# A change to a kernel

A Trainium2 kernel in raw Bass. Each change is traced through the code before it is run; then its result is given, and at the end why.

## The inputs

From the reference program:

~~~python
D_MODEL = 1024
BATCH = 1
SEQ = 512
DEPTH = 2
N_MIXERS = 2
BLOCK_Q = 128
EPS = 1e-6
FOX_HEADS = 16
FOX_HEAD_DIM = D_MODEL // FOX_HEADS
FOX_IN = 3 * D_MODEL + FOX_HEADS
FORGET_BIAS_INIT = 3.0
MLA_HEADS = 16
MLA_Q_RANK = 384
MLA_KV_RANK = 256
MLA_NOPE_DIM = 64
MLA_ROPE_DIM = 32
MLA_V_DIM = 64
MLA_QK_DIM = MLA_NOPE_DIM + MLA_ROPE_DIM
MLA_IN = MLA_Q_RANK + MLA_KV_RANK + MLA_ROPE_DIM
ROPE_THETA = 10000.0
N_GROUPS = 4
EXPERTS_PER_GROUP = 4
N_EXPERTS = N_GROUPS * EXPERTS_PER_GROUP
TOP_K_IN_GROUP = 2
D_EXPERT = 256
N_FOX_LAYERS = (DEPTH + 1) // 2
N_MLA_LAYERS = DEPTH // 2
DEPTH_2 = 1
CHUNK = 64
MIX_WIDTH = D_MODEL
CONV_WIDTH = MIX_WIDTH // 2
CONV_KSIZE = 31
RW_WIDTH = MIX_WIDTH - CONV_WIDTH
RW_HEAD_DIM = 64
RW_HEADS = RW_WIDTH // RW_HEAD_DIM
LORA_W = 64
LORA_A = 64
LORA_G = 128
RW_PROJ = 3 * RW_WIDTH + LORA_W + LORA_A + LORA_G
IN_PROJ = 2 * CONV_WIDTH + RW_PROJ
PEER_HEADS = 8
PEER_NKEYS = 128
PEER_TOPK = 16
PEER_QDIM = 256
LN_EPS = 1e-5
def setup_inputs(seed=0):
    out = dict(first_inputs(seed))
    for name, value in second_inputs(seed + 1).items():
        if name != "x":
            out[name + "_2"] = value
    return out
def setup_inputs(seed=0):
    import zlib
    import numpy as np
    out = dict(_drawn_inputs(seed))
    spreads = {}
    factors = {'b_ada': 3.082,
     'mix_norm': 7.409,
     'ffn_norm': 3.352,
     'fox_q_norm': 7.809,
     'fox_k_norm': 8.0,
     'mla_q_lat_norm': 8.0,
     'mla_kv_lat_norm': 8.0,
     'mla_q_norm': 8.0,
     'mla_k_norm': 8.0,
     'moe_b_grp': 8.0,
     'moe_b_rt': 8.0,
     'cond_b_2': 5.15,
     'conv_b_2': 8.0,
     'conv_ln_g_2': 55.103,
     'conv_ln_b_2': 200.0,
     'rw_w2_2': 38.852,
     'rw_a0_2': 8.0,
     'rw_kk_2': 61.047,
     'rw_ka_2': 35.507,
     'rw_rk_2': 4.498,
     'rw_lnx_g_2': 64.0,
     'rw_lnx_b_2': 200.0,
     'ln1_b_2': 2.804,
     'ln2_b_2': 2.781}
    for name, (base, spread) in spreads.items():
        noise = np.random.default_rng([zlib.crc32(name.encode()), seed]).standard_normal(out[name].shape)
        drawn = base * np.exp(spread * noise) if base else spread * noise
        out[name] = __import__('jax').numpy.asarray(drawn.astype(out[name].dtype))
    for name, factor in factors.items():
        out[name] = (out[name] * factor).astype(out[name].dtype)
    return out
~~~

## The kernel

This version passes the check below. Parts that the changes do not touch are left out, as marked.

~~~python
import math
from collections import namedtuple
from contextlib import ExitStack, contextmanager
import numpy as np
import concourse.bass as bass
from concourse import mybir
F32 = mybir.dt.float32
F32R = mybir.dt.float32r
BF16 = mybir.dt.bfloat16
I32 = mybir.dt.int32
U32 = mybir.dt.uint32
ACT = mybir.ActivationFunctionType
ALU = mybir.AluOpType
AX = mybir.AxisListType.X
P = 128
SEQ = 512
TILES = SEQ // P
D = 1024
KD = D // P
# ... lines 20 to 35 left out
    before = None
    def __init__(self, nc, name):
        self.nc, self.name, self.ctx, self.sem_ctx, self.sems = nc, name, ExitStack(), ExitStack(), []
    def sb(self, name, shape, dtype=F32):
        return self.ctx.enter_context(self.nc.sbuf_tensor(f"{self.name}_{name}", list(shape), dtype))
    def ps(self, name, shape, dtype=F32):
        return self.ctx.enter_context(self.nc.psum_tensor(f"{self.name}_{name}", list(shape), dtype))
    def sem(self, name):
        self.sems.append(self.sem_ctx.enter_context(self.nc.semaphore(f"{self.name}_{name}")))
        return self.sems[-1]
# ... lines 46 to 53 left out
                def _(pool):
                    for sem in Stage.before.sems:
                        pool.sem_clear(sem)
# ... lines 57 to 62 left out
        Stage.before = self
# ... lines 64 to 69 left out
        cls.before = None
class Chain:
    def __init__(self, eng, sem):
        self.eng, self.sem, self.n = eng, sem, 0
# ... lines 74 to 79 left out
    ORDER, SLOTS, SHIFT, SCALE = (2, 3, 0, 1, 4, 5), 3, 0, 1
    w_dram = a["w_ada0"]
# ... lines 82 to 85 left out
        acc, pt = s.ps("acc", [P, SLOTS, BANK]), s.ps("pt", [P, 2, KD, P])
# ... lines 87 to 90 left out
        mod = g.mod[:].rearrange("p j d -> p (j d)")
# ... lines 92 to 194 left out
    RING = 4
    def __init__(self, nc, s, g, w_dram, room, first, count, chunks, acc=None):
        self.nc, self.g, self.w_dram = nc, g, w_dram
        self.first, self.steps = first, KD * count
        self.ring, self.acc = room, s.sb("side_acc", [P, 2, D]) if acc is None else acc
# ... lines 200 to 218 left out
        rows = self.steps // KD
# ... lines 220 to 232 left out
        row, k, u = n // KD, n % KD, n % self.RING
        c = self.g.c_act[:, 0 if self.first + row < 9 else 1, k:k + 1]
        acc = self.acc[:, row % 2]
# ... lines 236 to 245 left out
    def __init__(self, nc, s, g, bias_dram, first, mod, banks, at=0, wide=False, sums=None, gain=None, gain_at=None):
        self.gain_dram, self.gain = gain, s.sb("late_gain", [P, D])[:] if gain is not None and gain_at is None else gain_at
        self.nc, self.g, self.first, self.mod, self.banks, self.at = nc, g, first, mod, banks, at
# ... lines 249 to 294 left out
        scale = self.mod[:, 1]
# ... lines 296 to 314 left out
        SLOTS = 2 if rows is None else TILES
# ... lines 316 to 411 left out
def pieces_of(w_dram, width, ks, keep=None, scale=None):
# ... lines 413 to 419 left out
        self.nc, self.g, self.kind, self.pieces, self.gated, self.width = nc, g, kind, pieces, s.gated, D // pieces
# ... lines 421 to 441 left out
    def load(self, sp, pieces=(0, 1)):
# ... lines 443 to 453 left out
        part = s.sb("part", [P, 2, pieces[0].width]) if gate is not None else None
        acc = s.ps("acc", [P, 2, TILES, BANK])
# ... lines 456 to 520 left out
                def round_(n, part=slice(None)):
                    act.wait_ge(w_in[n % 2], 16 * (n // 2) + 16)
                    if n >= 2:
                        act.wait_ge(summed, TILES * (n - 1))
                    nc.scalar.copy(of(w_hi, n)[:, part], of(raw, n)[:, part]).then_inc(w_rounded, 1)
# ... lines 526 to 585 left out
            def _(pool):
                for e in extras:
                    e.gpsimd(pool)
# ... lines 589 to 592 left out
        self.at = {n: m for m, n in enumerate(sorted(jobs))}
    def place(self, n):
        rows = self.jobs[n][0]
        _, tiles, heads, dk = rows.shape
# ... lines 597 to 611 left out
        self.first, self.last = first, last
# ... lines 613 to 630 left out
        self.nc, self.g, self.w_dram, self.b_dram, self.scratch, self.cum_q = nc, g, w_dram, b_dram, scratch, cum_q
        self.w, self.b = s.sb("gate_w", [P, KD, HEADS]), s.sb("gate_b", [HEADS, 1])
        self.logits, self.turned = acc[:HEADS, 1, 0], acc[:, 0, 0, :TILES * HEADS].rearrange("p (t h) -> p t h", h=HEADS)
        self.z, self.low, self.soft, self.ones, self.cum = room
        self.l_split, self.kept, self.chunks = l_split, kept, chunks
        self.gate_in, self.gate_summed, self.order, self.steps, self.stored, self.turn = (
            s.sem(x) for x in ("gate_in", "gate_summed", "gate_order", "gate_steps", "gate_stored", "gate_turn"))
# ... lines 638 to 688 left out
    AHEAD = 2
# ... lines 690 to 694 left out
        low, total, inv = s.sb("low", [P, 2]), s.sb("total", [P, TILES]), s.sb("inv", [P, 2])
# ... lines 696 to 699 left out
        copied, turned, kept = s.sem("copied"), s.sem("turned"), s.sem("kept")
# ... lines 701 to 724 left out
            def _(pool):
                with pool.Fori(0, HEADS) as h:
                    pool.wait_ge(turned, h + 1)
                    for to, jobs in ((qs, q_rows), (ks, k_rows)):
                        for columns, rows, inv in jobs:
                            nc.gpsimd.tensor_tensor(to[:, :, columns], rows(h), inv[:, :, bass.ds(h, 1)].to_broadcast(
                                [P, TILES, columns.stop - columns.start]), ALU.mult).then_inc(copied, 1)
# ... lines 732 to 880 left out
        best, best_at = s.sb("best", [P, TILES, 8]), s.sb("best_at", [P, TILES, 8], U32)
        group, is_group = s.sb("group", [P, TILES, 1]), s.sb("is_group", [P, TILES, GROUPS])
# ... lines 883 to 885 left out
        chosen = s.sb("chosen", [P, TILES, GROUPS, PER_GROUP])
# ... lines 887 to 891 left out
        more, upto, before = s.sb("more", [P, GROUPS]), s.sb("upto", [P, GROUPS]), s.sb("before", [P, GROUPS])
        past, owner = s.sb("past", [P, MORE, GROUPS]), s.sb("owner", [P, MORE])
        row = s.sb("row", [P, MORE, PER_GROUP])
        of_token = s.sb("of_token", [P, TILES, GROUPS])
        rank, base, full = s.sb("rank", [P, TILES]), s.sb("base", [P, TILES]), s.sb("full", [P, TILES])
        block_of, inner, place = s.sb("block_of", [P, TILES]), s.sb("inner", [P, TILES]), s.sb("place", [P, TILES])
# ... lines 898 to 908 left out
        iota = lambda n: g.iota[:, :n].unsqueeze(1).to_broadcast([P, TILES, n])
        with s.block() as block:
            @block.sync
            def _(sp):
                late.sync(sp, -1)
            @block.gpsimd
            def _(pool):
                late.gpsimd(pool)
                pool.wait_ge(rows_out, 16 * TILES)
                pool.wait_ge(kept, 1)
                for b in range(2):
                    pool.indirect_dma_start(rows[:, b], None, rows_dram,
                                            bass.IndirectOffsetOnAxis(ap=at.token[:, b:b + 1], axis=0)).then_inc(g.rows_in[b], 16)
# ... lines 922 to 1032 left out
    places = [g.hT[:, 2 * m:2 * m + 2].rearrange("p a (b n) -> p (a b) n", n=P) for m in range(4)]
    if extra is not None:
        places = places + [extra[:, m] for m in range(2)]
# ... lines 1036 to 1047 left out
        bent, bent_t = s.sb("bent", [P, 2, D_EXPERT]), s.sb("bent_t", [P, 2, FK, P])
# ... lines 1049 to 1052 left out
        low = s.ps("low", [P, HALVES, BANK])
# ... lines 1054 to 1056 left out
        gu_rounded, gu_split, lifted = s.sem("gu_rounded"), s.sem("gu_split"), s.sem("lifted")
# ... lines 1058 to 1197 left out
                def bend(n):
                    act.wait_ge(lifted, n + 1)
                    if n >= 2:
                        act.wait_ge(bent_turned, n - 1)
                    nc.scalar.activation(bent[:, n % 2], risen[:, n % 2, :D_EXPERT], ACT.Silu).then_inc(bent_done, 1)
# ... lines 1203 to 1277 left out
        loaded, order, ready, bent = s.sem("loaded"), s.sem("order"), s.sem("ready"), s.sem("bent")
# ... lines 1279 to 1282 left out
            def _(sp):
                sp.dma_start(columns[:], a["mla_lat"]).then_inc(loaded, 16)
                sp.dma_start(pos_i[:], a["positions"]).then_inc(loaded, 16)
                sp.dma_start(freq[:], a["freq"]).then_inc(loaded, 16)
                sp.dma_start(gains[:], a["mla_rope_gains"]).then_inc(loaded, 16)
                early_loads(sp)
            @block.tensor
            def _(pe):
                for c in range(kq + kkv):
                    if c >= 4:
                        pe.wait_ge(kept, c - 3)
                    for t in range(TILES):
                        last = nc.tensor.transpose(pt[:, c % 4, t], low[:, t, c * P:(c + 1) * P], g.ident[:])
                    last.then_inc(turned, 1)
# ... lines 1297 to 1356 left out
        heads = self.parts[:, n % 2].rearrange("p j h d -> p j (h d)")[:, :, :shape[1] * shape[2]]
        part = [heads[:, j].rearrange("p (a d) -> p a d", d=shape[2]) for j in range(4)]
# ... lines 1359 to 1380 left out
        self.nc, self.total, self.rope_square, self.at = nc, total, rope_square, at
# ... lines 1382 to 1404 left out
            def _(pe):
                for t in range(TILES):
                    if t >= 2:
                        pe.wait_ge(kept, t - 1)
                    for c in range(chunks):
                        last = nc.tensor.transpose(pt[:, t % 2, c], cols[:, c, t * P:(t + 1) * P], g.ident[:])
                    last.then_inc(done, 1)
            @block.scalar
            def _(act):
                for t in range(TILES):
                    act.wait_ge(done, t + 1)
                    nc.scalar.copy(keeps[t], pt[:, t % 2].rearrange("p c n -> p (c n)")).then_inc(kept, 1)
def hybrid_in(nc, g, name, w_in_dram, mu_dram, conv_w, conv_b, pT, out, raw, w_in, early):
    PAD, CONV_CHUNKS, SLOTS, RAWS = TAPS - 1, 2 * CC, 2, RAW_CHUNKS
# ... lines 1419 to 1427 left out
        bent = g.mod[:, 0:CC * SEQ // D].rearrange("p a (b n) -> p (a b) n", n=SEQ)
        acc = s.ps("acc", [P, SLOTS, BANK])
# ... lines 1430 to 1463 left out
                def round_(n):
                    act.wait_ge(w_in[n % RAWS], 16 * (n // RAWS) + 16)
                    if n >= CONV_CHUNKS + SLOTS:
                        act.wait_ge(summed, n - SLOTS + 1)
                    nc.scalar.copy(w_hi[:, n % SLOTS], raw[:, n % RAWS]).then_inc(w_rounded, 1)
# ... lines 1469 to 1499 left out
                def split(m):
                    slot, place = (CONV_CHUNKS + m) % SLOTS, (CONV_CHUNKS + m) % RAWS
                    dve.wait_ge(w_rounded, m + 1)
                    v.tensor_tensor(w_lo[:, slot], raw[:, place], w_hi[:, slot].bitcast(F32), ALU.subtract).then_inc(w_split, 1)
# ... lines 1504 to 1529 left out
    key = xm[:, K_AT:K_AT + RC]
    with Stage(nc, name) as s:
        col, w2a2, g2 = s.sb("col", [P, 5, RC]), g.mod[:, 0, :RW], g.mod[:, 0, RW:]
        of_head, to_head, heads = s.sb("of_head", [P, RC, RW_HEADS]), s.sb("to_head", [RW_HEADS, RC, P]), s.sb("heads", [P, 2])
        fresh, bent, less = g.mod[:, 1, :SEQ], g.mod[:, 1, SEQ:], s.sb("less", [P, RC])
# ... lines 1535 to 1541 left out
        turn, acc, sum_ = s.ps("turn", [P, 2, SEQ]), s.ps("acc", [P, 4, SEQ]), s.ps("sum", [P, SEQ])
        pairs = acc[:].rearrange("p a (u n) -> p (a u) n", n=P)
        loaded, turned, copied, bent_done, sent, taken = (s.sem(x) for x in ("loaded", "turned", "copied", "bent_done", "sent", "taken"))
        squared, summed, rooted, inverted, given, kept = (s.sem(x) for x in ("squared", "summed", "rooted", "inverted", "given", "kept"))
        gate_bent, less_done, lifted, scanned, grown, normal = (s.sem(x) for x in ("gate_bent", "less_done", "lifted", "scanned", "grown", "normal"))
        measured, ready, kappa_done, bonus_in, bonus_out = (s.sem(x) for x in ("measured", "ready", "kappa_done", "bonus_in", "bonus_out"))
        paired, pulled, found, times, back, zeroed, placed = (s.sem(x) for x in ("paired", "pulled", "found", "times", "back", "zeroed", "placed"))
# ... lines 1549 to 1560 left out
            def _(sp):
                for dst, src in ((w2a2, "w2a2"), (col, "rw_col"), (fresh, "fresh"), (of_head, "of_head"), (to_head, "to_head"),
                                 (g2, "rw_g2"), (heads, "heads")):
                    sp.dma_start(dst[:], a[src]).then_inc(loaded, 16)
            @block.gpsimd
            def _(pool):
                nc.gpsimd.memset(o.solved[:], 0.0).then_inc(zeroed, 1)
# ... lines 1568 to 1665 left out
                then = Chain(dve, s.sem("steps"))
# ... lines 1667 to 1727 left out
    rows, solved, gated = o.rows, o.solved, o.spare
# ... lines 1729 to 1748 left out
        acc, rest = s.ps("acc", [P, 2 * RC, RW_DIM]), s.ps("rest", [P, BANK])
# ... lines 1750 to 1753 left out
        gains_in, shifted, bent, measured, rooted = (s.sem(x) for x in ("gains_in", "shifted", "bent", "measured", "rooted"))
# ... lines 1755 to 1758 left out
            def _(sp):
                sp.dma_start(masks[:], a["masks"]).then_inc(loaded, 16)
                sp.dma_start(span[:], a["span"]).then_inc(loaded, 16)
                for dst, src in ((conv_gain, "conv_gain"), (conv_shift, "conv_shift"), (gain, "rw_gain"), (shift, "rw_shift")):
                    sp.dma_start(dst[:], a[src]).then_inc(gains_in, 16)
                early.load(sp, (0,))
                sp.wait_ge(state_done, UNITS)
                early.load(sp, (1,))
# ... lines 1767 to 1795 left out
                    nc.tensor.matmul(mid[:, m % 2, :RW_DIM], nef[:, m % 4, 0], rows["value"][:, t, cols[m]],
                                     start=True, stop=True).then_inc(nv_done, 1)
# ... lines 1798 to 2005 left out
            def _(sp):
                sp.dma_start(gain[:], g_dram).then_inc(loaded, 16)
                sp.dma_start(shift[:], b_dram).then_inc(loaded, 16)
                if rows_dram is not None:
                    for t in range(TILES):
                        sp.wait_ge(done, t + 1)
                        sp.dma_start(rows_dram[t * P:(t + 1) * P], g.x[:, t]).then_inc(stored, 16)
                    sp.wait_ge(stored, 16 * TILES)
            @block.scalar
            def _(act):
                act.wait_ge(ready, 1)
                nc.scalar.activation(root[:], rstd[:], ACT.Sqrt).then_inc(rooted, 1)
# ... lines 2018 to 2041 left out
def two_norms(nc, g, name, gain_dram, shift_dram, first, hi, lo):
    SHIFT, FACTOR = 0, 1
    with Stage(nc, name) as s:
# ... lines 2045 to 2053 left out
        with s.block() as block:
            @block.sync
            def _(sp):
                sp.dma_start(gain[:], gain_dram).then_inc(loaded, 16)
                sp.dma_start(shift[:], shift_dram).then_inc(loaded, 16)
            @block.gpsimd
            def _(pool):
                nc.gpsimd.memset(eps[:], LN_EPS).then_inc(set_, 1)
            @block.tensor
            def _(pe):
                for t in range(TILES):
                    pe.wait_ge(shifted, t + 1)
                    if t >= 2:
                        pe.wait_ge(left, 2 * (t - 1))
                    for k in range(KD):
                        last = nc.tensor.transpose(pt[:, t % 2, k], rows_of(t)[:, k * P:(k + 1) * P], g.ident[:])
                    last.then_inc(turned, 1)
            @block.scalar
            def _(act):
# ... lines 2073 to 2084 left out
                for t in range(TILES):
                    act.wait_ge(turned, t + 1)
                    for half in range(2):
                        ks = slice(half * KD // 2, (half + 1) * KD // 2)
                        nc.scalar.copy(hi[:, ks, t * P:(t + 1) * P], pt[:, t % 2, ks]).then_inc(rounded, 1)
            @block.vector
            def _(dve):
# ... lines 2092 to 2095 left out
                def split(t):
                    tokens = slice(t * P, (t + 1) * P)
                    for half in range(2):
                        ks = slice(half * KD // 2, (half + 1) * KD // 2)
                        dve.wait_ge(rounded, 2 * t + half + 1)
                        v.tensor_tensor(lo[:, ks, tokens], pt[:, t % 2, ks], hi[:, ks, tokens].bitcast(F32), ALU.subtract).then_inc(left, 1)
# ... lines 2102 to 2111 left out
                for t in range(TILES):
# ... lines 2113 to 2117 left out
                         v.scalar_tensor_tensor(rows_of(t), g.x[:, t], off[:, t:t + 1], g.mod[:, FACTOR], ALU.add, ALU.mult))
                    v.scalar_tensor_tensor(rows_of(t), rows_of(t), rstd2[:, t:t + 1], g.mod[:, SHIFT], ALU.mult, ALU.add).then_inc(shifted, 1)
                    if t:
                        split(t - 1)
                split(TILES - 1)
KEYS, TOP, PEER_HEADS = 128, 16, 8
# ... lines 2124 to 2136 stand in the diff
        w_hi, w_lo = s.sb("w_hi", [P, 2, KD, P], F32R), s.sb("w_lo", [P, 2, KD, P], F32R)
        keys = s.sb("keys", [P, LISTS, KEYS])
        query = s.sb("query", [P, 2, SEQ])
        score = s.sb("score", [P, 2, TILES, KEYS])
        made, scores = s.ps("made", [P, 2, BANK]), s.ps("scores", [P, 2, TILES, KEYS])
# ... lines 2142 to 2147 stand in the diff
                for n in range(LISTS):
                    if n >= 2:
                        sp.wait_ge(w_split, n - 1)
# ... lines 2151 to 2156 stand in the diff
                    pe.wait_ge(w_split, n + 1)
                    if n >= 2:
                        pe.wait_ge(kept, n - 1)
                    for k in range(KD):
                        last = passes(nc, made[:, n % 2], (w_hi[:, n % 2, k], w_lo[:, n % 2, k]), (hi[:, k], lo[:, k]), k == 0, k == KD - 1)
                    last.then_inc(summed, 1)
                multiply(0)
                pe.wait_ge(loaded, 16)
                for n in range(LISTS):
# ... lines 2166 to 2168 left out
                    if n >= 2:
                        pe.wait_ge(stored, n - 1)
# ... lines 2171 to 2174 left out
            def _(act):
                def round_(n):
                    act.wait_ge(w_in[n % 2], 16 * (n // 2) + 16)
                    if n >= 2:
                        act.wait_ge(summed, n - 1)
                    nc.scalar.copy(w_hi[:, n % 2], raw[:, n % 2]).then_inc(w_rounded, 1)
# ... lines 2181 to 2188 left out
                for n in range(LISTS):
                    if n + 2 < LISTS:
                        round_(n + 2)
                    if n + 1 < LISTS:
                        keep(n + 1)
                    act.wait_ge(scored, n + 1)
# ... lines 2195 to 2200 stand in the diff
                    pool.wait_ge(w_rounded, n + 1)
                    nc.gpsimd.tensor_tensor(w_lo[:, n % 2], raw[:, n % 2], w_hi[:, n % 2].bitcast(F32), ALU.subtract).then_inc(w_split, 1)
# ... lines 2203 to 2212 stand in the diff
def is_ahead(n):
    return n % 8 in AHEAD_OF_8
def nth_ahead(n):
# ... lines 2216 to 2244 stand in the diff
        up_in, raised_out = ([s.sem(f"{x}{u}") for u in range(n)] for x, n in (("up_in", RAWS), ("raised_out", 2)))
        up_rounded, up_split, lifted, bent = (s.sem(x) for x in ("up_rounded", "up_split", "lifted", "bent"))
        turned, copied, order, picked = (s.sem(x) for x in ("turned", "copied", "order", "picked"))
        found_out, weighed, weighed_too = (s.sem(x) for x in ("found_out", "weighed", "weighed_too"))
        summed, kept, low_done, grown_done = (s.sem(x) for x in ("summed", "kept", "low_done", "grown_done"))
        def group(t, n):
            return (t - 1) * GROUPS_ + n
        def first_of(t):
            return sum(AT_PICK[:t - 1]) + (t - 1) * GROUPS_ // AT_GROUPS
        def beside_pick(t):
            return range(first_of(t), first_of(t) + AT_PICK[t - 1])
        def beside_group(t, n):
            return first_of(t) + AT_PICK[t - 1] + n // AT_GROUPS
        def behind_group(t, n):
            start = beside_group(t, n)
            return range(start, start + (n % AT_GROUPS == AT_GROUPS - 1))
        REST = range(first_of(TILES), AHEAD)
        with s.block() as block:
            @block.sync
            def _(sp):
                def load(m):
                    sp.dma_start(raw_up[m % RAWS], a["peer_u"][chunk_ahead(m)]).then_inc(up_in[m % RAWS], 16)
                def store(t, piece):
                    keys = slice(piece * KEYS // STORES, (piece + 1) * KEYS // STORES)
# ... lines 2269 to 2282 stand in the diff
                    for j, m in enumerate(steps):
                        move(m, t - 1, range(j * STORES // len(steps), (j + 1) * STORES // len(steps)) if t > 1 else ())
                    for n in range(GROUPS_):
                        for m in behind_group(t, n):
                            move(m)
                for j, m in enumerate(REST):
                    move(m, TILES - 1, range(j * STORES // len(REST), (j + 1) * STORES // len(REST)))
                sp.wait_ge(stored, 16 * STORES * len(PARTS))
                for u in range(2):
                    sp.wait_ge(raised_out[u], 16 * (AHEAD // 2))
# ... lines 2293 to 2302 stand in the diff
                    if part == AT_GROUPS - 1:
                        last.then_inc(lifted, 1)
                def lift(steps):
                    for m in steps:
                        for part in range(AT_GROUPS):
                            lift_part(m, part)
                def weigh(t, n):
                    m = group(t, n)
                    pe.wait_ge(weighed, m + 1)
                    pe.wait_ge(weighed_too, m + 1)
# ... lines 2313 to 2320 left out
                for t in PARTS:
                    lift(beside_pick(t)[:-AT_TURN])
                    pe.wait_ge(picked, t)
                    pe.wait_ge(kept, 2 * group(t, 0))
# ... lines 2325 to 2329 left out
                    pe.wait_ge(copied, t)
                    for n in range(GROUPS_):
                        weigh(t, n)
                        lift_part(beside_group(t, n), n % AT_GROUPS)
                lift(REST)
# ... lines 2335 to 2343 stand in the diff
                        act.wait_ge(lifted, m + 1)
                        if m >= 2:
                            act.wait_ge(raised_out[m % 2], 16 * (m // 2))
                        nc.scalar.activation(raised[:, m % 2], risen[:, m % 2, :DENSE], ACT.Gelu).then_inc(bent, 1)
                        if m + 2 < AHEAD:
                            round_(m + 2)
                def weigh(t, n):
                    m = group(t, n)
# ... lines 2352 to 2358 stand in the diff
                    for half in range(2):
                        token = n * GROUP + half * BANK_TOKENS
                        act.wait_ge(summed, 2 * m + half + 1)
                        nc.scalar.copy(stage[:, :, token:token + BANK_TOKENS],
                                       acc[:, m % SLOTS, half].rearrange("p (j n) -> p n j", j=BANK_TOKENS)).then_inc(kept, 1)
# ... lines 2364 to 2453 stand in the diff
    CHUNKS, LOOP, GOT, DENSE, HALVES = KEYS, 16, 4, SEQ - P, D // BANK
    AHEAD_OF_LOOP = nth_ahead(LOOP)
    T = TILES - 1
    with Stage(nc, name) as s:
        raw_up, raw_down = landing(g, 1)
        raw_up = [raw_up[u][0] for u in range(2)]
        up_hi, up_lo = s.sb("up_hi", [P, 2, KD, P], F32R), s.sb("up_lo", [P, 2, KD, P], F32R)
        down_hi, down_lo = s.sb("down_hi", [P, 2, D], F32R), s.sb("down_lo", [P, 2, D], F32R)
        weights, lifted_ahead = s.sb("weights", [P, 2, DENSE]), s.sb("lifted_ahead", [P, 2, DENSE])
        bent, risen_bent = s.sb("bent", [P, 2, DENSE]), s.sb("risen_bent", [P, 2, DENSE])
# ... lines 2464 to 2467 left out
        low, risen = s.ps("low", [P, T, HALVES, BANK]), s.ps("risen", [P, 2, BANK])
        up_in, down_in, w_in, ahead_in = ([s.sem(f"{x}{u}") for u in range(2)] for x in ("up_in", "down_in", "w_in", "ahead_in"))
        got_up_in, got_down_in = ([s.sem(f"{x}{u}") for u in range(GOT)] for x in ("got_up_in", "got_down_in"))
        up_rounded, up_split, down_rounded, down_split = (s.sem(x) for x in ("up_rounded", "up_split", "down_rounded", "down_split"))
        lifted, bent_done, made, rounded, split, lowered = (s.sem(x) for x in ("lifted", "bent_done", "made", "rounded", "split", "lowered"))
# ... lines 2473 to 2475 left out
        def steps(eng, body):
# ... lines 2477 to 2487 left out
        def nth(u, i):
# ... lines 2489 to 2500 left out
        with s.block() as block:
# ... lines 2502 to 2600 left out
                def bend(n, u, i):
                    m = nth(u, i)
                    act.wait_ge(lifted, m + 1)
                    if known(m - 2):
                        act.wait_ge(made, n + 1 - back_two(u))
                    nc.scalar.activation(risen_bent[:, slot(u)], risen[:, slot(u), :DENSE], ACT.Gelu).then_inc(bent_done, 1)
# ... lines 2607 to 2629 left out
            def _(dve):
# ... lines 2631 to 2689 left out
                v.tensor_tensor(acc_rows, acc_rows, g.mod[:, 2], ALU.mult).then_inc(gated, 1)
                dve.wait_ge(gated, 1)
                v.scalar_tensor_tensor(g.x[:, 0], g.x[:, 0], ALPHA, acc_rows, ALU.mult, ALU.add).then_inc(done, 1)
                for t in range(T):
# ... lines 2694 to 2698 left out
                    v.tensor_tensor(part, low[:, t].rearrange("p a n -> p (a n)"), g.mod[:, 2], ALU.mult).then_inc(gated, 1)
                    dve.wait_ge(gated, t + 2)
                    v.scalar_tensor_tensor(g.x[:, t + 1], g.x[:, t + 1], ALPHA, part, ALU.mult, ALU.add).then_inc(done, 1)
def peer(nc, g, name, a, rows, sum_rows):
    with ExitStack() as own:
        row_found = own.enter_context(nc.sbuf_tensor(f"{name}_row_found", [P, 3, PICKS], F32))
        rows_at = own.enter_context(nc.sbuf_tensor(f"{name}_rows_at", [P, PICKS], U32))
        hi, lo = (own.enter_context(nc.sbuf_tensor(f"{name}_h_{x}", [P, KD, SEQ], F32R)) for x in ("hi", "lo"))
        stored = own.enter_context(nc.semaphore(f"{name}_stored"))
        w_dram = nc.dram_tensor(f"{name}_w", [KEYS, P, SEQ - P], F32, kind="Internal").ap()
# ... lines 2709 to 2717 stand in the diff
        def sb(name, shape, dtype=F32):
            return own.enter_context(nc.sbuf_tensor(name, shape, dtype))
        g = Global()
        g.x = sb("x", [P, TILES, D])
        g.hT = sb("hT", [P, KD, SEQ])
        g.mod, g.next = sb("mod", [P, HALF_ROWS, D]), sb("next", [P, HALF_ROWS, D])
# ... lines 2724 to 2726 left out
        g.gu_got, g.dn_got, g.rows_in, g.fetched = ([own.enter_context(nc.semaphore(f"{x}{u}")) for u in range(n)] for x, n in (
# ... lines 2728 to 2744 left out
def fox(nc, g, a):
    with nc.sbuf_tensor("fox_o", [P, TILES, D], F32) as o, nc.sbuf_tensor("fox_raw", [P, 2, KD * HALF], F32) as raw:
        with ExitStack() as own:
            qkv = own.enter_context(nc.sbuf_tensor("fox_qkv", [P, TILES, 3 * D], F32))
            total = own.enter_context(nc.sbuf_tensor("fox_total", [P, TILES, 2 * HEADS], F32))
            inv = own.enter_context(nc.sbuf_tensor("fox_inv", [P, TILES, 2 * HEADS], F32))
            cum_q = own.enter_context(nc.sbuf_tensor("fox_cum_q", [P, TILES, HEADS], F32))
            sums = nc.dram_tensor("fox_sums", [HEADS, SEQ], F32, kind="Internal").ap()
            q, k, v = (qkv[:, :, j * D:(j + 1) * D] for j in range(3))
            chunks, per = 3 * D // HALF, HALF // FOX_DK
            def beside(s, acc, l_split, kept):
# ... lines 2756 to 2775 left out
        project_rows(nc, g, "fox_out", None, KD, out_of, rows=o, gate=g.mod[:, 2], x=g.x,
                     beside=lambda s, acc, l_split, kept: [SideSums(nc, s, g, a["side_w"], o, 8, 2, D // HALF), Moments(nc, s, g, "rms", D // HALF),
                                                          LateRows(nc, s, g, a["side_b"], 0, g.next, [acc[:, 1, 2], acc[:, 1, 3]], gain=a["ffn_gain"][0])])
def mla(nc, g, a):
    kq, kkv = Q_RANK // P, KV_RANK // P
    LOW = Q_RANK + KV_RANK + ROPE
    with nc.sbuf_tensor("mla_low", [P, TILES, LOW], F32) as low, nc.sbuf_tensor("mla_o", [P, TILES, HEADS * DV], F32) as o, \
            nc.sbuf_tensor("mla_raw", [P, 2, KD * LOW // 2], F32) as raw:
# ... lines 2784 to 2787 left out
        with ExitStack() as own:
            def sb(name, shape):
                return own.enter_context(nc.sbuf_tensor(f"mla_{name}", shape, F32))
# ... lines 2791 to 2825 left out
def moe(nc, g, a, layer, late):
# ... lines 2827 to 2830 left out
    with ExitStack() as own:
        raw = own.enter_context(nc.sbuf_tensor(f"{name}_raw", [P, GU_SLOTS, KD, BANK], F32))
# ... lines 2833 to 2836 left out
        w_in = [early.enter_context(nc.semaphore(f"{name}_w_in{u}")) for u in range(GU_SLOTS)]
# ... lines 2838 to 2877 left out
            def sb(name, *shape):
                return own.enter_context(nc.sbuf_tensor(f"rw_{name}", [P, *shape], F32))
# ... lines 2880 to 2974 left out
~~~

## The check

Each version is built for the chip and then run in the instruction-level simulator with its race detector on. The run must end, and the outputs must be finite and agree with the reference within bounds. A version can fail by a data race, a semaphore race, a deadlock, NaN or inf, wrong values, a read of memory that it has not written, or a refusal by the build. The simulator fills memory that was never written with NaN and refuses most reads of bytes that still belong to an earlier tile.

## Change 1, to the kernel above

~~~diff
--- before.py
+++ after.py
@@ -2124,13 +2124,19 @@
 PICKS = PEER_HEADS * TOP
 GROUP = 8
 SET = 4
-def top16(then, v, lists):
+def top16(then, v, lists, beside=None):
     then(*[v.max(values[:, :8], work) for values, at, work in lists])
     then(*[v.max_index(at[:, :8], values[:, :8], work) for values, at, work in lists])
+    if beside is not None:
+        beside()
     then(*[v.match_replace(work, values[:, :8], work, NEG) for values, at, work in lists])
     then(*[v.max(values[:, 8:], work) for values, at, work in lists])
+    if beside is not None:
+        beside()
     then(*[v.max_index(at[:, 8:], values[:, 8:], work) for values, at, work in lists])
-def peer_scores(nc, name, hi, lo, w_dram, keys_dram, value, at):
+def candidates(value, t, h):
+    return (value[:, t, 2 * h].unsqueeze(2).to_broadcast([P, TOP, TOP]), value[:, t, 2 * h + 1].unsqueeze(1).to_broadcast([P, TOP, TOP]))
+def peer_scores(nc, name, hi, lo, w_dram, keys_dram, value, at, up_dram, raw_up, up_hi, up_lo, both, best, place):
     LISTS = 2 * PEER_HEADS
     with Stage(nc, name) as s:
         raw = s.sb("raw", [P, 2, KD, P])
@@ -2142,6 +2148,7 @@
         loaded, w_in = s.sem("loaded"), [s.sem(f"w_in{u}") for u in range(2)]
         w_rounded, w_split, summed, kept = (s.sem(x) for x in ("w_rounded", "w_split", "summed", "kept"))
         scored, stored, order, used = (s.sem(x) for x in ("scored", "stored", "order", "used"))
+        up_in, up_rounded = [s.sem(f"up_in{u}") for u in range(2)], s.sem("up_rounded")
         with s.block() as block:
             @block.sync
             def _(sp):
@@ -2151,6 +2158,9 @@
                     sp.dma_start(raw[:, n % 2], w_dram[n]).then_inc(w_in[n % 2], 16)
                     if n == 1:
                         sp.dma_start(keys[:], keys_dram).then_inc(loaded, 16)
+                    if n >= LISTS - 2:
+                        c = n - LISTS + 2
+                        sp.dma_start(raw_up[c], up_dram[chunk_ahead(c)]).then_inc(up_in[c], 16)
             @block.tensor
             def _(pe):
                 def multiply(n):
@@ -2195,6 +2205,10 @@
                     if n >= 2:
                         act.wait_ge(used, n - 1)
                     nc.scalar.copy(score[:, n % 2], scores[:, n % 2]).then_inc(stored, 1)
+                    if n in (LISTS - 3, LISTS - 2):
+                        c = n - LISTS + 3
+                        act.wait_ge(up_in[c], 16)
+                        nc.scalar.copy(up_hi[:, c], raw_up[c]).then_inc(up_rounded, 1)
             @block.gpsimd
             def _(pool):
                 for n in range(LISTS):
@@ -2203,10 +2217,19 @@
             @block.vector
             def _(dve):
                 then = Chain(dve, order)
+                v = nc.vector
                 for n in range(LISTS):
                     dve.wait_ge(stored, n + 1)
-                    top16(then, nc.vector, [(value[:, t, n], at[:, t, n], score[:, n % 2, t]) for t in range(TILES)])
+                    top16(then, v, [(value[:, t, n], at[:, t, n], score[:, n % 2, t]) for t in range(TILES)])
                     dve.sem_inc(used, 1)
+                    if n % 4 == 3:
+                        heads = (n // 2 - 1, n // 2)
+                        then(*[v.tensor_tensor(both[:, h % 2], *candidates(value, 0, h), ALU.add) for h in heads])
+                        top16(then, v, [(best[:, h], place[:, h], both[:, h % 2].rearrange("p a b -> p (a b)")) for h in heads])
+                    if n >= LISTS - 2:
+                        c = n - LISTS + 2
+                        dve.wait_ge(up_rounded, c + 1)
+                        v.tensor_tensor(up_lo[:, c], raw_up[c], up_hi[:, c].bitcast(F32), ALU.subtract)
 AHEAD_OF_8 = (1, 4, 6)
 AHEAD = KEYS // 8 * len(AHEAD_OF_8)
 STORES = 8
@@ -2216,29 +2239,25 @@
     return n // 8 * len(AHEAD_OF_8) + sum(x < n % 8 for x in AHEAD_OF_8)
 def chunk_ahead(m):
     return m // len(AHEAD_OF_8) * 8 + AHEAD_OF_8[m % len(AHEAD_OF_8)]
-def peer_ahead(nc, g, name, hi, lo, value, at, row_found, rows_at, stored, w_dram, raised_dram, a):
+def peer_ahead(nc, g, name, hi, lo, value, at, raw_up, up_hi, up_lo, both, best, place, row_found, rows_at, stored, w_dram, raised_dram, a):
     SLOTS, GROUPS_, DENSE = 3, P // GROUP, SEQ - P
     BANK_TOKENS = BANK // KEYS
-    AT_PICK, AT_TURN, AT_GROUPS, EXP_AT, RING, LATER, BY_ACT, RAWS = (11, 10, 10), 2, 4, 4, 3, 3, 4, 3
+    AT_PICK, AT_TURN, AT_GROUPS, EXP_AT, RING, LATER, BY_ACT, RAWS, READY = (10, 9, 9), 2, 4, 6, 3, 4, 4, 3, 2
+    PLACES = 10
     PART = KD // AT_GROUPS
     PARTS = range(1, TILES)
     wide = [P, PEER_HEADS, TOP, TOP]
     with Stage(nc, name) as s:
-        up_hi, up_lo = s.sb("up_hi", [P, 2, KD, P], F32R), s.sb("up_lo", [P, 2, KD, P], F32R)
-        raw_up = [g.hT[:, 4 * u:4 * u + 2].rearrange("p a (b n) -> p (a b) n", n=P) for u in range(2)] + [
-            g.next[:, 1].rearrange("p (b n) -> p b n", n=P)]
         raised = s.sb("raised", [P, 2, DENSE])
         stage, found = s.sb("stage", [P, KEYS, P]), s.sb("found", [P, 3, PICKS])
-        of_pick = s.sb("of_pick", [P, 3, P])
+        of_pick = s.sb("of_pick", [P, GROUPS_, 3, GROUP])
         hot_room = s.sb("hot", [P, RING - 1, 2, GROUP, KEYS])
-        hot = [hot_room[:, u] for u in range(RING - 1)] + [g.hT[:].rearrange("p (j k) n -> p j (k n)", j=2)[:, :, 2 * SEQ:].rearrange(
-            "p j (a n) -> p j a n", n=KEYS)]
+        hot = [hot_room[:, u] for u in range(RING - 1)] + [
+            g.hT[:, 4:].rearrange("p (j k) (a n) -> p j (k a) n", j=2, n=KEYS)]
         rows_as = s.sb("rows_as", [P, PICKS])
-        key = s.sb("key", [P, 2 * PEER_HEADS, TOP])
-        both = g.next[:, 2].rearrange("p (h a b) -> p h a b", h=SET, a=TOP)
-        match = g.mod[:, 0:2].rearrange("p j d -> p (j d)").rearrange("p (h k a) -> p h k a", h=PEER_HEADS, k=TOP)
-        best, place = s.sb("best", [P, PEER_HEADS, TOP]), s.sb("place", [P, PEER_HEADS, TOP], U32)
-        half_at, half = s.sb("half_at", [P, PEER_HEADS, TOP], U32), s.sb("half", [P, PEER_HEADS, TOP])
+        key = s.sb("key", [P, 2 * PEER_HEADS, TOP], BF16)
+        match = g.mod[:, 0].bitcast(BF16).rearrange("p (h k a) -> p h k a", h=PEER_HEADS, k=TOP)
+        half_at, half = s.sb("half_at", [P, PEER_HEADS, TOP], U32), s.sb("half", [P, PEER_HEADS, TOP], BF16)
         low, grown = s.sb("low", [P, PEER_HEADS, TOP]), s.sb("grown", [P, PEER_HEADS, TOP])
         total, inv = s.sb("total", [P, PEER_HEADS]), s.sb("inv", [P, PEER_HEADS])
         acc, risen = s.ps("acc", [P, SLOTS, 2, BANK]), s.ps("risen", [P, 2, BANK])
@@ -2269,14 +2288,14 @@
                     sp.wait_ge(kept, 2 * group(t, GROUPS_))
                     sp.dma_start(w_dram[keys, :, (t - 1) * P:t * P].rearrange("n p t -> p n t"), stage[:, keys]).then_inc(stored, 16)
                 def move(m, t=0, pieces=()):
-                    if m + RAWS < AHEAD:
-                        sp.wait_ge(up_split, m + 1)
+                    if READY <= m and m + RAWS < AHEAD:
+                        sp.wait_ge(up_split, m - READY + 1)
                         load(m + RAWS)
                     for piece in pieces:
                         store(t, piece)
                     sp.wait_ge(bent, m + 1)
                     sp.dma_start(raised_dram[m], raised[:, m % 2]).then_inc(raised_out[m % 2], 16)
-                for m in range(RAWS):
+                for m in range(READY, READY + RAWS):
                     load(m)
                 for t in PARTS:
                     steps = beside_pick(t)
@@ -2293,10 +2312,9 @@
             @block.tensor
             def _(pe):
                 def lift_part(m, part):
-                    if part == 0:
-                        pe.wait_ge(up_split, m + 1)
-                        if m >= 2:
-                            pe.wait_ge(bent, m - 1)
+                    if part == 0 and m >= READY:
+                        pe.wait_ge(up_split, m - READY + 1)
+                        pe.wait_ge(bent, m - 1)
                     for k in range(part * PART, (part + 1) * PART):
                         last = passes(nc, risen[:, m % 2, :DENSE], (up_hi[:, m % 2, k], up_lo[:, m % 2, k]),
                                       (hi[:, k, P:], lo[:, k, P:]), k == 0, k == KD - 1)
@@ -2335,9 +2353,8 @@
             @block.scalar
             def _(act):
                 def round_(m):
-                    act.wait_ge(up_in[m % RAWS], 16 * (m // RAWS) + 16)
-                    if m >= 2:
-                        act.wait_ge(lifted, m - 1)
+                    act.wait_ge(up_in[m % RAWS], 16 * ((m - READY) // RAWS) + 16)
+                    act.wait_ge(lifted, m - 1)
                     nc.scalar.copy(up_hi[:, m % 2], raw_up[m % RAWS]).then_inc(up_rounded, 1)
                 def bend(steps):
                     for m in steps:
@@ -2352,7 +2369,7 @@
                     act.wait_ge(found_out, m + 1)
                     for j in range(BY_ACT):
                         row = hot[m % RING][:, 1, j]
-                        last = nc.scalar.activation(row, row, ACT.Copy, scale=of_pick[:, 2, n * GROUP + j:n * GROUP + j + 1])
+                        last = nc.scalar.activation(row, row, ACT.Copy, scale=of_pick[:, n, 2, j:j + 1])
                     last.then_inc(weighed, 1)
                 def keep(t, n):
                     m = group(t, n)
@@ -2364,90 +2381,93 @@
                 def grow(pick):
                     act.wait_ge(low_done, pick)
                     nc.scalar.activation(grown[:], low[:], ACT.Exp).then_inc(grown_done, 1)
-                for m in range(2):
-                    round_(m)
                 for t in PARTS:
                     bend(beside_pick(t)[:EXP_AT])
                     grow(t)
                     bend(beside_pick(t)[EXP_AT:])
-                    if t > 1:
-                        act.wait_ge(stored, 16 * STORES * (t - 1))
                     for n in range(GROUPS_):
                         weigh(t, n)
+                        if n == 1 and t > 1:
+                            act.wait_ge(stored, 16 * STORES * (t - 1))
                         if n:
                             keep(t, n - 1)
                             bend(behind_group(t, n - 1))
                     keep(t, GROUPS_ - 1)
                     bend(behind_group(t, GROUPS_ - 1))
-                bend(REST[:EXP_AT])
+                bend(REST[:1])
                 grow(TILES)
-                bend(REST[EXP_AT:])
-            @block.gpsimd
-            def _(pool):
-                def split(steps):
-                    for m in steps:
-                        if m < AHEAD:
-                            pool.wait_ge(up_rounded, m + 1)
-                            nc.gpsimd.tensor_tensor(up_lo[:, m % 2], raw_up[m % RAWS], up_hi[:, m % 2].bitcast(F32), ALU.subtract).then_inc(up_split, 1)
-                def then_split(steps):
-                    split([m + 2 for m in steps])
-                split(range(2))
-                for t in PARTS:
-                    then_split(beside_pick(t))
-                    pool.wait_ge(copied, t)
-                    for n in range(GROUPS_):
-                        m = group(t, n)
-                        pool.wait_ge(found_out, m + 1)
-                        rows = hot[m % RING][:, 1, BY_ACT:]
-                        nc.gpsimd.tensor_tensor(rows, rows, of_pick[:, 2, n * GROUP + BY_ACT:(n + 1) * GROUP].unsqueeze(2).to_broadcast(
-                            [P, GROUP - BY_ACT, KEYS]), ALU.mult).then_inc(weighed_too, 1)
-                        if n >= LATER:
-                            then_split(behind_group(t, n - LATER))
-                    for n in range(GROUPS_ - LATER, GROUPS_):
-                        then_split(behind_group(t, n))
-                then_split(REST)
+                bend(REST[1:])
             @block.vector
             def _(dve):
                 v = nc.vector
                 then = Chain(dve, order)
-                def pick(t, nth, found_out):
-                    then(v.tensor_copy(key[:], at[:, t]))
+                def split(steps):
+                    for m in steps:
+                        if m + 2 < AHEAD:
+                            dve.wait_ge(up_rounded, m + 2 - READY + 1)
+                            v.tensor_tensor(up_lo[:, m % 2], raw_up[(m + 2) % RAWS], up_hi[:, m % 2].bitcast(F32),
+                                            ALU.subtract).then_inc(up_split, 1)
+                def choose(t, chosen, placed, beside):
                     for start in range(0, PEER_HEADS, SET):
                         heads = range(start, start + SET)
-                        then(*[v.tensor_tensor(both[:, h % SET], value[:, t, 2 * h].unsqueeze(2).to_broadcast([P, TOP, TOP]),
-                                               value[:, t, 2 * h + 1].unsqueeze(1).to_broadcast([P, TOP, TOP]), ALU.add) for h in heads])
-                        top16(then, v, [(best[:, h], place[:, h], both[:, h % SET].rearrange("p a b -> p (a b)")) for h in heads])
-                    v.tensor_tensor(low[:], best[:], best[:, :, 0:1].to_broadcast([P, PEER_HEADS, TOP]), ALU.subtract).then_inc(low_done, 1)
+                        then(*[v.tensor_tensor(both[:, h % SET], *candidates(value, t, h), ALU.add) for h in heads])
+                        beside()
+                        top16(then, v, [(chosen[:, h], placed[:, h], both[:, h % SET].rearrange("p a b -> p (a b)")) for h in heads], beside)
+                def find(t, chosen, placed, found_out, beside):
+                    v.tensor_tensor(low[:], chosen[:], chosen[:, :, 0:1].to_broadcast([P, PEER_HEADS, TOP]), ALU.subtract).then_inc(low_done, 1)
+                    then(v.tensor_copy(key[:], at[:, t]))
                     for j, (op, by) in enumerate(((ALU.logical_shift_right, 4), (ALU.bitwise_and, TOP - 1))):
-                        then(v.tensor_scalar(half_at[:], place[:], by, None, op))
+                        then(v.tensor_scalar(half_at[:], placed[:], by, None, op))
                         then(v.tensor_copy(half[:], half_at[:]))
                         then(v.tensor_tensor(match, half[:].unsqueeze(3).to_broadcast(wide),
                                              g.iota[:, :TOP].unsqueeze(1).unsqueeze(1).to_broadcast(wide), ALU.is_equal))
+                        beside()
                         then(v.tensor_tensor(match, match, key[:, j::2].unsqueeze(2).to_broadcast(wide), ALU.mult))
-                        then(v.tensor_reduce(found_out[:, j].rearrange("p (h k) -> p h k", h=PEER_HEADS), match, AX, ALU.add))
-                    dve.wait_ge(grown_done, nth)
+                        for width in (TOP // 2, TOP // 4, TOP // 8):
+                            then(v.tensor_tensor(match[:, :, :, :width], match[:, :, :, :width], match[:, :, :, width:2 * width], ALU.add))
+                        then(v.tensor_tensor(found_out[:, j].rearrange("p (h k) -> p h k", h=PEER_HEADS), match[:, :, :, 0], match[:, :, :, 1], ALU.add))
+                        beside()
+                    dve.wait_ge(grown_done, t if t else TILES)
                     then(v.tensor_reduce(total[:], grown[:], AX, ALU.add))
                     then(v.reciprocal(inv[:], total[:]))
                     return v.tensor_tensor(found_out[:, 2].rearrange("p (h k) -> p h k", h=PEER_HEADS), grown[:],
                                            inv[:].unsqueeze(2).to_broadcast([P, PEER_HEADS, TOP]), ALU.mult)
+                def between(steps, places):
+                    at_place = iter(range(places))
+                    def beside():
+                        u = next(at_place)
+                        split(steps[u * len(steps) // places:(u + 1) * len(steps) // places])
+                    return beside
                 for t in PARTS:
+                    beside = between(beside_pick(t)[:-AT_TURN], PLACES)
+                    choose(t, best[1], place[1], beside)
                     if t > 1:
                         dve.wait_ge(turned, t - 1)
-                    pick(t, t, found).then_inc(picked, 1)
+                    find(t, best[1], place[1], found, beside).then_inc(picked, 1)
                     dve.wait_ge(turned, t)
                     if t > 1:
                         dve.wait_ge(weighed, group(t, 0))
-                        dve.wait_ge(weighed_too, group(t, 0))
-                    v.tensor_copy(of_pick[:], acc[:, group(t, 0) % SLOTS, 0, :3 * P].rearrange("p (j n) -> p j n", j=3)).then_inc(copied, 1)
+                    v.tensor_copy(of_pick[:], acc[:, group(t, 0) % SLOTS, 0, :3 * P].rearrange("p (j n k) -> p n j k", j=3, k=GROUP)).then_inc(copied, 1)
                     dve.wait_ge(copied, t)
                     for n in range(GROUPS_):
                         m = group(t, n)
                         if m >= RING:
                             dve.wait_ge(summed, 2 * (m - RING) + 2)
-                        v.tensor_tensor(hot[m % RING], g.iota[:].unsqueeze(1).unsqueeze(1).to_broadcast([P, 2, GROUP, KEYS]),
-                                        of_pick[:, :2, n * GROUP:(n + 1) * GROUP].unsqueeze(3).to_broadcast([P, 2, GROUP, KEYS]),
+                        rows, seconds = GROUP + BY_ACT, hot[m % RING][:, 1]
+                        v.tensor_tensor(hot[m % RING].rearrange("p j a n -> p (j a) n")[:, :rows], g.iota[:].unsqueeze(1).to_broadcast([P, rows, KEYS]),
+                                        of_pick[:, n].rearrange("p j k -> p (j k)")[:, :rows].unsqueeze(2).to_broadcast([P, rows, KEYS]),
                                         ALU.is_equal).then_inc(found_out, 1)
-                then(pick(0, TILES, row_found))
+                        for j in range(BY_ACT, GROUP):
+                            last = v.tensor_scalar(seconds[:, j], g.iota[:], of_pick[:, n, 1, j:j + 1], of_pick[:, n, 2, j:j + 1],
+                                                   ALU.is_equal, ALU.mult)
+                        last.then_inc(weighed_too, 1)
+                        if n < AT_TURN:
+                            split(beside_pick(t)[n - AT_TURN:][:1])
+                        if n >= LATER:
+                            split(behind_group(t, n - LATER))
+                    for n in range(GROUPS_ - LATER, GROUPS_):
+                        split(behind_group(t, n))
+                then(find(0, best[0], place[0], row_found, between(REST, 4)))
                 then(v.scalar_tensor_tensor(rows_as[:], row_found[:, 1], float(KEYS), row_found[:, 0], ALU.mult, ALU.add))
                 then(v.tensor_copy(rows_at[:], rows_as[:]))
 def peer_chunks(nc, g, name, hi, lo, rows, found, rows_at, stored, w_dram, raised_dram, a, acc_rows):
@@ -2709,9 +2729,19 @@
         raised_dram = nc.dram_tensor(f"{name}_raised", [AHEAD, P, SEQ - P], F32, kind="Internal").ap()
         two_norms(nc, g, f"{name}_norms", a["ln1_g"], a["ln1_b"], rows, hi, lo)
         lists = [P, TILES, 2 * PEER_HEADS, TOP]
-        with nc.sbuf_tensor(f"{name}_value", lists, F32) as value, nc.sbuf_tensor(f"{name}_at", lists, U32) as at:
-            peer_scores(nc, f"{name}_scores", hi, lo, a["peer_wq"], a["peer_keys"], value, at)
-            peer_ahead(nc, g, f"{name}_ahead", hi, lo, value, at, row_found, rows_at, stored, w_dram, raised_dram, a)
+        with ExitStack() as until_chunks:
+            def sb(x, shape, dtype=F32):
+                return until_chunks.enter_context(nc.sbuf_tensor(f"{name}_{x}", shape, dtype))
+            value, at = sb("value", lists), sb("at", lists, U32)
+            up_hi, up_lo = sb("up_hi", [P, 2, KD, P], F32R), sb("up_lo", [P, 2, KD, P], F32R)
+            best, place = ([sb(f"{x}{u}", [P, PEER_HEADS, TOP], dtype) for u in range(2)] for x, dtype in (("best", F32), ("place", U32)))
+            raw_up = [g.hT[:, 2 * u:2 * u + 2].rearrange("p a (b n) -> p (a b) n", n=P) for u in range(2)] + [
+                g.next[:, 1].rearrange("p (b n) -> p b n", n=P)]
+            both = g.next[:, 2].rearrange("p (h a b) -> p h a b", h=SET, a=TOP)
+            peer_scores(nc, f"{name}_scores", hi, lo, a["peer_wq"], a["peer_keys"], value, at, a["peer_u"], raw_up, up_hi, up_lo,
+                        both, best[0], place[0])
+            peer_ahead(nc, g, f"{name}_ahead", hi, lo, value, at, raw_up, up_hi, up_lo, both, best, place, row_found, rows_at, stored,
+                       w_dram, raised_dram, a)
         peer_chunks(nc, g, f"{name}_chunks", hi, lo, rows, row_found, rows_at, stored, w_dram, raised_dram, a, sum_rows)
 def build_program(nc, a, out):
     with ExitStack() as own:
~~~

### Trace

1. The diff, in order.
 - `top16` gains a `beside` callback, called twice; `candidates` is new.
 - `peer_scores` loads dense chunks 0 and 1 into `raw_up` (semaphores `up_in0/1`), rounds them on ACT (`up_rounded`) and forms `up_lo` on DVE. It also picks tile 0 into `best[0]`, `place[0]` through `both`.
 - `peer_ahead` has new `AT_PICK`, `EXP_AT`, `LATER`, `READY=2` and `PLACES=10`.
 - `of_pick` becomes `[P,16,3,8]`, `key`, `half` and `match` become BF16, and the third `hot` slot moves to `g.hT[:,4:]`.
 - The SP, PE and ACT counts shift by `READY`.
 - The gpsimd block goes. DVE takes its splits and its `weighed_too` share, and `pick` becomes `choose` and `find`.
 - `peer` allocates the shared buffers over both stages.

2. `top16`: do the callbacks break its order? They sit between `then` calls and touch only `up_lo`, `raw_up` and `up_hi`, disjoint from `values` and `work`. The call from `peer_scores` passes none.

3. `peer_scores` loads. At n=14 SP waits `w_split` ≥ 13 and loads c=0; at n=15 it waits ≥ 14 and loads c=1. ACT at n=13 waits `up_in[0]` ≥ 16. Could ACT starve that load? Split 13 belongs to list 12, whose `round_(12)` ACT issued at n=10; `round_(13)` came at n=11. No cycle. DVE at n=14 and 15 waits `up_rounded` ≥ 1 and 2.

4. The last `up_lo[:, 1]` subtraction has no increment. Who orders it before the next stage's PE? The block end is left out. In `two_norms`, the last `lo` split increments `left`, yet PE waits only to 2*(t-1), so values already cross that boundary without a semaphore wait. The new write is the last DVE work of the same kind of block.

5. Tile 0 picks: n=3 gives heads 0 and 1 from lists 0..3; n=15 gives heads 6 and 7 from lists 12..15. Each list's `value` was finished by a `then`. `both[:, h % 2]` uses two slots, re-used only behind chained calls. Every head of `best[0]` and `place[0]` is written.

6. Borrowed memory: `hT` is 8 rows of 512. `raw_up` 0 and 1 take rows 0:2 and 2:4, slot 2 is `next[:,1]`, `both` is `next[:,2]` (4*256 = 1024), and hot slot 2 takes rows 4:8 (2*8*128 = 2048 elements). All are disjoint. Are `hT` and `next` free one stage earlier? The old `peer_ahead` already overwrote them, and the `peer_scores` arguments carry neither except under the new names. `match` needs 2048 BF16, exactly the 4096 bytes of `mod[:,0]`.

7. Step ranges: parts hold 10+4, 9+4, 9+4. `first_of` is 0, 14, 27, 40, so REST = 40..47 and AHEAD = 48. `choose` calls `beside` 3 times per set, 6 in all, and `find` 4 times: 10 = PLACES. For tile 0, `find` alone gives 4, matching `between(REST, 4)`. The iterator never runs dry.

8. Ring counts. SP preloads chunks 2, 3, 4 into slots 2, 0, 1. `round_(2)` waits `up_in[2]` ≥ 16; `round_(5)` waits the same semaphore ≥ 32; `round_(4)` waits `up_in[1]` ≥ 16. `round_(m)` waits `lifted` ≥ m-1, so chunk m-2 has been read from `up_hi` and `up_lo`. `split(m)` handles chunk m+2 with `up_rounded` ≥ m+1. PE lifts m ≥ 2 at `up_split` ≥ m-1 and `bent` ≥ m-1. SP reloads slot m%3 at `up_split` ≥ m-1. All agree; chunk 47 is split at m=45.

9. Deadlock around `grow`? In part 1 eight steps go over ten places; the six places in `choose` finish steps 0..3, chunks 2..5. ACT bends 0..5 before `grow(1)`, needing chunk 5 at most: present. `low_done` precedes the `find` splits; split(6) waits for bend(6), which follows `grow`. In part 2, seven steps give 6*7//10 = 4, so 14..17 yield chunks up to 19, and `bend(19)` is the last before `grow`. Part 3 has the same shape. REST: only bend(40) precedes `grow(4)`; chunk 40 was split at m=38.

10. During groups in part 1, DVE at n=0 and 1 splits steps 8 and 9 (chunks 10, 11); PE lifts chunk 10 at n=0 and 11 at n=4. Chunk 12 needs `split(10)` at n=7; its rounding is in `bend(10)`, which ACT reaches at n=4. PE wants chunk 12 at n=8 and chunk 13 at n=12, split at n=11. DVE at n=7 also waits `summed` 10, from PE group 4, already released by ACT's weigh(4). Every arrow points backwards.

11. `hot` writes: the first `is_equal` covers 12 of 16 rows, eight of j=0 and four of j=1; four `tensor_scalar` calls cover j=1 rows 4..7. ACT scales rows 0..3 only. Both pointer scalars are F32, so they have the same dtype, as the Trainium skill's VectorE page requires for two `[P,1]` scalars. `weighed_too` rises on the fourth; that page's engine queue is strict FIFO. PE still waits both semaphores. Slot re-use waits `summed` ≥ 2*(m-3)+2.

12. Overwriting `of_pick` lost its `weighed_too` wait. Could an old reader remain? ACT readers are covered by `weighed`. DVE readers belong to groups that PE waited for through `weighed_too` before `turned` t, and DVE waits `turned`.

13. BF16: indices reach 127 and halves 15, exact in BF16; a row of `match` holds one nonzero, so the width 8, 4, 2 additions stay exact, and the final add writes F32. No reduction now writes BF16. The size-changing `bitcast` is the least certain builder step; the printed lines show no refusal.

14. `stored` now guards at n=1, before `keep(t, 0)`, the first write of `stage`. The SP stores of part t-1 depend on the pick bends, all issued earlier on ACT.

15. Space in `peer_ahead`: second `best` and `place` +1024, `key` -512, `half` -256, so about +256 bytes net; the total cannot be formed. `peer_scores` gains about 18 KiB, but its own buffers total about 40 KiB, while `peer_ahead` holds 64 KiB in `stage` alone.

16. Forecast: no fault is found. The riskiest new access is DVE's split into `up_lo` while PE lifts; `act.wait_ge(lifted, m - 1)` before `up_rounded` closes it. Residual doubt lies in the BF16 view and the tight SBUF total.

Verdict before the run: it passes the check (chance of passing: 83 in 100).

### Result

The version passed the check. It also gave the right result on a Trainium2 chip.

## Why change 1 passed

A near version deadlocked:

~~~text
DeadlockException: Deadlock detected!
simulate(): machine quiescent with 11 timeline(s) still parked — deadlock:
  Core 0: ACT waits for PE, PE waits for DVE, DVE waits for ACT.
  The program has branches, so an instruction said to be still to come may never run.
  Core 0: ACT is stuck at I-19711 (EventSemaphore, just before kernel.py:2364): peer_ahead_lifted (Sem211) is 8 and must be >= 9. PE I-18107 (Matmult, kernel.py:410) would add 1, but comes 28 instructions after I-18078, where PE is stuck; 39 more instructions would add to it.
[cut]
~~~

From that version to this one:

~~~diff
--- before.py
+++ after.py
@@ -2440,5 +2440,5 @@
                     return beside
                 for t in PARTS:
-                    beside = between(beside_pick(t), PLACES)
+                    beside = between(beside_pick(t)[:-AT_TURN], PLACES)
                     choose(t, best[1], place[1], beside)
                     if t > 1:
@@ -2462,4 +2462,6 @@
                                                    ALU.is_equal, ALU.mult)
                         last.then_inc(weighed_too, 1)
+                        if n < AT_TURN:
+                            split(beside_pick(t)[n - AT_TURN:][:1])
                         if n >= LATER:
                             split(behind_group(t, n - LATER))
~~~

The easiest break was the order of the last two pick splits. PE runs `lift(beside_pick(t)[:-AT_TURN])` and then `pe.wait_ge(picked, t)`; in part 1 it lifts chunks 0 to 7, so `lifted` reaches 8. DVE raises `picked` only at the end of `find`. `split(8)` waits for `round_(10)`, which ACT issues after `bend(8)`, and `bend(8)` waits for `lifted` ≥ 9.

The near version passed all ten steps to `between(beside_pick(t), PLACES)`, one per place, so `split(8)` and `split(9)` stood in `find` ahead of `picked`. Its message shows that ring: ACT held at `lifted` 8, needing 9; PE waiting for DVE, likely at `picked`; DVE waiting for ACT, likely in `split(8)`.

Here `between(beside_pick(t)[:-AT_TURN], PLACES)` keeps the splits at 0 to 7. The last, `split(7)`, needs `bend(7)` and `lifted` 8, which PE supplies before `picked`. `split(beside_pick(t)[n - AT_TURN:][:1])` does steps 8 and 9 at groups 0 and 1, after `picked`. The rule comes from the code: no split before `picked` may need a lift after it.

The trace in hindsight. Steps 9 and 10 decided it: eight steps inside the pick, steps 8 and 9 at n=0 and 1. Neither tested the edge that broke the near version, PE's wait on `picked`; step 9 tested only `grow`, and step 16 named a different risk.

Step 2's "The call from `peer_scores`" is a miscount: there are two calls, both without `beside`. Step 11's "that page's engine queue is strict FIFO" is misattributed: the Trainium skill's TensorE and PSUM pages state it.

Step 10 rested on left-out PE lines for the lifts of chunks 8 and 9, step 4 on the left-out block end, step 6 partly on left-out uses of `hT` and `next`. The result settles the BF16 view and the space doubt.

To carry over. When work that waits on another engine moves into a phase that ends by releasing a third, check for its last steps that everything they wait for is issued before that release, not after.
